# A change to a kernel

A Trainium2 kernel in Tile for eight cores. Each change is traced through the code before it is run; then its result is given, and at the end why.

## The inputs

From the reference program:

~~~python
D_MODEL = 1024
BATCH = 1
SEQ = 512
DEPTH = 2
CHUNK = 64
EPS = 1e-6
NEG_INF = -1e30
N_BRANCH = 3
BR_WIDTH = 512
SGU_BLOCK = 128
SGU_GROUPS = 8
SGU_GROUP_DIM = BR_WIDTH // SGU_GROUPS
MLA_HEADS = 8
MLA_NOPE = 64
MLA_ROPE = 32
MLA_V = 64
MLA_QK = MLA_NOPE + MLA_ROPE
MLA_Q_RANK = 256
MLA_KV_RANK = 128
ROPE_BASE = 10000.0
Q_BLOCK = 128
CA_HEADS = 8
CA_HEAD_DIM = BR_WIDTH // CA_HEADS
LEFT_CHUNKS = 8
BAND = (LEFT_CHUNKS + 1) * CHUNK
REL_CLIP = 128
IN_WIDTHS = (BR_WIDTH, BR_WIDTH, BR_WIDTH,
             MLA_Q_RANK, MLA_KV_RANK, MLA_ROPE, BR_WIDTH,
             BR_WIDTH, BR_WIDTH, BR_WIDTH, BR_WIDTH,
             N_BRANCH * D_MODEL)
D_IN = sum(IN_WIDTHS)
kernel_name = "hybrid_sgu_mla_chunkattn_streaming"
_drawn_inputs = setup_float32
def setup_float32(seed: int = 0) -> dict:
    key = jax.random.key(0)
    ks = jax.random.split(key, 16)
    f32 = jnp.float32
    L, D = DEPTH, D_MODEL
    nrm = lambda k, shape, s: jax.random.normal(k, shape, f32) * s
    return {
        "x": jax.random.normal(ks[0], (BATCH, SEQ, D), f32),
        "w_in": nrm(ks[1], (L, D, D_IN), D ** -0.5),
        "pre_g": 1.0 + nrm(ks[2], (L, D), 0.1),
        "post_g": 1.0 + nrm(ks[3], (L, D), 0.1),
        "sgu_ln_g": 1.0 + nrm(ks[4], (L, BR_WIDTH), 0.1),
        "sgu_ln_b": nrm(ks[5], (L, BR_WIDTH), 0.02),
        "sgu_w": nrm(ks[6], (L, SGU_GROUPS, SGU_BLOCK, SGU_BLOCK), SGU_BLOCK ** -0.5),
        "sgu_b": 1.0 + nrm(ks[7], (L, SGU_GROUPS, SGU_BLOCK), 0.1),
        "mla_q_norm_g": 1.0 + nrm(ks[8], (L, MLA_Q_RANK), 0.1),
        "mla_kv_norm_g": 1.0 + nrm(ks[9], (L, MLA_KV_RANK), 0.1),
        "mla_w_uq": nrm(ks[10], (L, MLA_Q_RANK, MLA_HEADS * MLA_QK), MLA_Q_RANK ** -0.5),
        "mla_w_ukv": nrm(ks[11], (L, MLA_KV_RANK, MLA_HEADS * (MLA_NOPE + MLA_V)), MLA_KV_RANK ** -0.5),
        "ca_rel_bias": nrm(ks[12], (L, CA_HEADS, 2 * REL_CLIP + 1), 0.5),
        "w_branch": nrm(ks[13], (L, N_BRANCH, BR_WIDTH, D), BR_WIDTH ** -0.5),
        "gate_b": nrm(ks[14], (L, N_BRANCH, D), 0.1),
        "w_out": nrm(ks[15], (L, D, D), D ** -0.5),
    }
def setup_float32(seed=0):
    import zlib
    import numpy as np
    out = dict(_drawn_inputs(seed))
    spreads = {}
    factors = {'sgu_ln_b': 4.672, 'mla_q_norm_g': 4.733, 'mla_kv_norm_g': 2.946}
    for name, (base, spread) in spreads.items():
        noise = np.random.default_rng([zlib.crc32(name.encode()), seed]).standard_normal(out[name].shape)
        drawn = base * np.exp(spread * noise) if base else spread * noise
        out[name] = __import__('jax').numpy.asarray(drawn.astype(out[name].dtype))
    for name, factor in factors.items():
        out[name] = (out[name] * factor).astype(out[name].dtype)
    return out
def setup_inputs():
    return {k: jnp.asarray(v).astype(jnp.bfloat16) for k, v in setup_float32(0).items()}
~~~

## The kernel

This version passes the check below. Parts that the changes do not touch are left out, as marked.

~~~python
import numpy as np
import concourse.bass as bass
from concourse.replica_groups import CoreAddress, get_dma_mask_from_physical, logical_to_physical_core_id
from concourse import mybir
BF = mybir.dt.bfloat16
F32 = mybir.dt.float32
H16 = mybir.dt.float16
AF = mybir.ActivationFunctionType
ALU = mybir.AluOpType
AX = mybir.AxisListType
W = ("core_a", "core_b", "hbm")
G = [list(range(8))]
EPS = 1e-6
DEPTH = 4
L = 2
OFF = dict(u=0, v=512, za=1024, lat=1536, zb=1952, q=2464, k=2976, vc=3488, zc=4000, g=4512)
def input_shard_spec():
    return {
        "x": (None, W, None),
        "sgu_w": (None, W, None, None),
        "sgu_b": (None, W, None),
        "sgu_ln_g": (None, W),
        "sgu_ln_b": (None, W),
        "mla_w_uq": (None, None, W),
        "mla_w_ukv": (None, None, W),
        "ca_rel_bias": (None, W, None),
    }
def _consts():
    import ml_dtypes
    bf = ml_dtypes.bfloat16
    eye = np.eye(128, dtype=np.float32)
    anti = eye[::-1].copy()
    mask = np.zeros((128, 128), np.float32)
    mask[:64, 64:] = -1e30
    cb = np.concatenate([eye, anti, mask], axis=1).astype(bf)
    i = np.arange(128)
    pair = (i[:, None] % 64 == i[None, :] % 64).astype(np.float32) / 1024
    inv = (np.float32(10000.0) ** (-np.arange(16, dtype=np.float32) / np.float32(16))).astype(np.float32)
    ang = (np.arange(512, dtype=np.float32)[:, None] * inv[None, :]).astype(np.float32)
    cos, sin = np.cos(ang), np.sin(ang)
    tok = np.concatenate([cos, cos, -sin, sin], axis=1).astype(np.float32)
    ch = (np.concatenate([cos.T, cos.T, -sin.T, sin.T], axis=0) * 96 ** -0.5).astype(np.float32)
    ch = ch.astype(np.float16)
    return cb, pair, tok, ch
def kernel(tc, ins, outs):
    nc = tc.nc
    cb_np, pair_np, tok_np, ch_np = _consts()
    cb_d = nc.inline_tensor(cb_np, name="cst_bf")
    pair_d = nc.inline_tensor(pair_np, name="cst_pair")
    tok_d = nc.inline_tensor(tok_np, name="cst_tok")
    ch_d = nc.inline_tensor(ch_np, name="cst_ch")
    sp = nc.sync
    act = nc.scalar
    dve = nc.vector
    pool_e = nc.gpsimd
# ... lines 56 to 58 left out
    with contextlib.ExitStack() as st:
        st.enter_context(nc.allow_non_contiguous_dma(reason="small strided parameter loads"))
        P = st.enter_context(tc.sbuf_pool(name="persist", bufs=1))
        Wk = st.enter_context(tc.sbuf_pool(name="work", bufs=2))
        W3 = st.enter_context(tc.sbuf_pool(name="work3", bufs=3))
        W1 = st.enter_context(tc.sbuf_pool(name="work1", bufs=1))
        ps_big = st.enter_context(tc.psum_pool(name="ps_big", bufs=2))
        ps_pv = st.enter_context(tc.psum_pool(name="ps_pv", bufs=1))
        ps_s = st.enter_context(tc.psum_pool(name="ps_s", bufs=2))
        ps_pt = st.enter_context(tc.psum_pool(name="ps_pt", bufs=2))
        ps_o = st.enter_context(tc.psum_pool(name="ps_o", bufs=1))
        st.enter_context(tc.manual_schedule(engines={mybir.EngineType.PE, mybir.EngineType.DVE, mybir.EngineType.Activation, mybir.EngineType.Pool, mybir.EngineType.SP}))
        def T(shape, dt, name):
            return P.tile(shape, dt, name=name)
        def big(name, dt=F32, shape=(128, 512)):
            return ps_big.tile(list(shape), dt, name=name, tag="big")
        wz = T([128, 128], BF, "wz")
        dve.memset(wz[:], 0.0)
        x0 = T([128, 512], BF, "x0")
        cb = T([128, 384], BF, "cb")
        pgr = T([16, 128], BF, "pgr")
        pair = T([128, 128], F32, "pair")
# ... lines 81 to 87 left out
        ident, anti, mask = cb[:, 0:128], cb[:, 128:256], cb[:, 256:384]
        half = T([128, 128], BF, "half")
        dve.memset(half[:], 512.0)
        qTc = T([128, 512], H16, "qTc")
        kTc = T([128, 512], H16, "kTc")
        vc = T([128, 4, 128], H16, "vc")
        vm = T([128, 4, 128], H16, "vm")
        vh = T([128, 4, 128], BF, "vh")
        lnb_a = T([128, L, 128], BF, "lnb")
        for t in (qTc[64:128, :], kTc[64:128, :], vc[:, :, 64:128], vm[:, :, 64:128], vh[:, :, 64:128], lnb_a[:, :, 64:128]):
            pool_e.memset(t, 0.0)
        mhalf = T([128, 8], F32, "mhalf")
        dve.memset(mhalf[:], -0.5)
        invn = T([128, 1], F32, "invn")
        dve.memset(invn[0:64, :], 1.0 / 256)
        dve.memset(invn[64:128, :], 1.0 / 128)
        def warm(t, n, cols=512):
            for _ in range(n):
                pe.matmul(t[:, 0:cols], wz[:], wz[:].unsqueeze(1).to_broadcast((128, cols // 128, 128)), start=True, stop=True)
        lat0 = ps_o.tile([128, 512], F32, name="lat", tag="o")
        warm(lat0, 6)
        preg = T([128, L, 8], BF, "preg")
        ident16 = T([128, 128], H16, "ident16")
        w = ins["w_in"]
        wlat, whead, wg, wbr, wout = {}, {}, {}, {}, {}
        par = {}
        chain = []
        hold = []
        def ld(out, in_):
            x = sp.dma_start(out=out, in_=in_)
            while hold:
                tc.add_manual_dep(x.ins, hold.pop().ins.name, mybir.DependencyInfo(mybir.DependencyClass.Sync, mybir.DependencyReason.DATA), reason="weights behind an exchange")
            if len(chain) >= DEPTH:
                tc.add_manual_dep(x.ins, chain[-DEPTH].ins.name, mybir.DependencyInfo(mybir.DependencyClass.Sync, mybir.DependencyReason.DATA), reason="weight queue depth")
            chain.append(x)
            return x
        def load_lat(l):
            wlat[l] = T([128, 8, 416], BF, f"wlat{l}")
            src = w[l, :, OFF["lat"]:OFF["lat"] + 416].rearrange("(k p) c -> p k c", p=128)
            for k in (0, 2, 4, 6):
                ld(wlat[l][:, k:k + 2, :], src[:, k:k + 2, :])
        def load_head(l, names):
            if l not in whead:
                whead[l] = W1.tile([128, 8, 512], BF, name=f"whead{l}", tag=f"whead{l}")
            for nm in names:
                i = ["q", "k", "u", "za", "zb", "zc", "v", "vc"].index(nm)
                ld(whead[l][:, :, i * 64:(i + 1) * 64],
                   w[l, :, bass.ds(pid * 64 + OFF[nm], 64)].rearrange("(k p) c -> p k c", p=128))
        def load_gate(l):
            wg[l] = T([128, 8, 384], BF, f"wg{l}")
            for k in (0, 2, 4, 6):
                ld(wg[l][:, k:k + 2, :], w[l, k * 128:(k + 2) * 128, bass.ds(pid * 384 + OFF["g"], 384)].rearrange("(k p) c -> p k c", p=128))
        def load_br(l, n):
            wbr[l, n] = T([128, 4, 1024], BF, f"wbr{l}_{n}")
            src = ins["w_branch"][l, n].rearrange("(R i1 i0) d -> i1 R i0 d", R=8, i1=4)
            for i1 in range(4):
                ld(wbr[l, n][:, i1, :], src[i1])
        def load_out(l, k0, k1):
            if k0 == 0:
                wout[l] = W1.tile([128, 8, 1024], BF, name="wout")
            for k in range(k0, k1):
                ld(wout[l][:, k, :], ins["w_out"][l, k * 128:(k + 1) * 128, :])
        def sm(name, shape, src, dt=BF):
            t = T(shape, dt, name)
            sp.dma_start(out=t[:], in_=src)
            return t
        load_head(0, ["q", "k"])
        tokcs = T([128, 64], F32, "tokcs")
        sp.dma_start(out=tokcs[64:128, :], in_=tok_d[bass.ds(pid * 64, 64), :])
        scr = nc.dram_tensor("relx", [L, 512], BF)
        rel = ins["ca_rel_bias"]
        sp.dma_start(out=scr[:, 0:257], in_=rel[:, 0, :])
        sp.dma_start(out=scr[:, 257:512].unsqueeze(2), in_=rel[:, 0, 256:257].unsqueeze(2).to_broadcast((L, 255, 1)))
        rc_a = sm("relc", [128, L], rel[:, 0, 256:257].rearrange("l o -> o l").to_broadcast((128, L)))
        rows = T([12, 128], BF, "rows")
        sp.dma_start(out=rows[0:4, :], in_=ins["mla_q_norm_g"].rearrange("l (k p) -> (l k) p", p=128))
        sp.dma_start(out=rows[4:6, :], in_=ins["mla_kv_norm_g"][:, :])
        for i in range(L):
            sp.dma_start(out=rows[6 + 3 * i:9 + 3 * i, :], in_=ins["gate_b"].rearrange("l n d -> l (n d)")[i, bass.ds(pid * 384, 384)].rearrange("(m p) -> m p", p=128))
# ... lines 167 to 175 left out
        def load_hank(l):
            sp.dma_start(out=H_a[:, l, :, :], in_=bass.AP(tensor=scr[:, :].tensor, offset=1 + 512 * l, ap=[[1, 128], [128, 2], [1, 128]]))
        def load_up(l):
            sp.dma_start(out=wuq_a[:, l, :, 0:96], in_=ins["mla_w_uq"][l].rearrange("(k p) c -> p k c", p=128))
            sp.dma_start(out=wukv_a[:, l, :], in_=ins["mla_w_ukv"][l])
        def load_ws(l):
            sp.dma_start(out=ws_a[:, l, :], in_=ins["sgu_w"][l, 0])
        def load_post(l):
            for h in range(2):
                sp.dma_start(out=pg_a[h * 64:(h + 1) * 64, l, :], in_=ins["post_g"][l:l + 1, h * 512:(h + 1) * 512].to_broadcast((64, 512)))
        def load_after(l):
            if l == 0:
# ... lines 188 to 204 left out
                load_out(0, 0, 6)
            else:
                load_head(1, ["u", "za"])
                load_up(1)
# ... lines 209 to 215 left out
        def prep(l):
            d = par[l]
            pt = ps_pt.tile([128, 512], BF, name="pt_ws", tag="pt")
            pe.transpose(pt[:, 0:128], ws_a[:, l], ident)
            wsT = T([128, 128], BF, f"wsT{l}")
            d["wsT"] = wsT
            dve.tensor_copy(wsT[:], pt[:, 0:128])
            pool_e.affine_select(out=wsT[:], in_=wsT[:], pattern=[[1, 128]], compare_op=ALU.is_ge, fill=0.0, base=0, channel_multiplier=-1)
            lngf = T([64, 1], F32, f"lngf{l}")
            pool_e.tensor_copy(lngf[:], lng_a[:, l:l + 1])
            d["lng"] = lngf
        def prep_g(l):
            d = par[l]
            gbh = T([128, 3], F32, f"gbh{l}")
            d["gbh"] = gbh
            pool_e.tensor_scalar(gbh[:], cols_a[:, 6 + 3 * l:9 + 3 * l], 0.5, None, op0=ALU.mult)
        def prep_up(l):
            d = par[l]
            wuq = wuq_a[:, l]
            pool_e.tensor_copy(wuq[:, :, 96:112], wuq[:, :, 80:96])
            pool_e.tensor_copy(wuq[:, :, 112:128], wuq[:, :, 64:80])
            d["wuq"], d["wukv"] = wuq, wukv_a[:, l]
        def prep2(l):
            d = par[l]
            pw = ps_pt.tile([128, 512], F32, name="pw", tag="pt")
            pe.matmul(pw[:, 0:128], lnb_a[:, l], d["wsT"][:], start=True, stop=True)
            B2 = T([64, 128], F32, f"B2{l}")
            dve.tensor_tensor(B2[:], pw[0:64, 0:128], sgb_a[:, l], op=ALU.add)
            d["B2"] = B2
        def prep_lat(l):
            lg = T([128, 4], F32, f"lg{l}")
            pool_e.memset(lg[:], 1.0)
            pool_e.tensor_copy(lg[:, 0:1], cols_a[:, 2 * l:2 * l + 1])
            pool_e.tensor_copy(lg[:, 2:3], cols_a[:, 2 * l + 1:2 * l + 2])
            pool_e.tensor_copy(lg[:, 1:2], cols_a[:, 4 + l:5 + l])
            return lg
        def prep_bias(l):
            pb = ps_pt.tile([128, 512], F32, name="pb_rel", tag="pt")
            for i in range(2):
                pe.matmul(pb[:, i * 128:(i + 1) * 128], H_a[:, l, 1 - i, :], anti, start=True, stop=True)
            bias = T([128, 512], BF, f"bias{l}")
            rcf = T([128, 1], F32, f"rcf{l}")
            pool_e.tensor_copy(rcf[:], rc_a[:, l:l + 1])
            act.activation(bias[:, 0:128], wz[:], AF.Identity, bias=rcf[:])
            act.activation(bias[:, 128:256], wz[:], AF.Identity, bias=rcf[:])
            act.copy(bias[:, 256:512], pb[:, 0:256])
            pool_e.tensor_tensor(bias[:, 384:512], bias[:, 384:512], mask, op=ALU.add)
            return bias
        def rms_small(ss_ap, name):
            tot = ps_s.tile([128, 512], F32, name=f"tot_{name}", tag="s")
            pe.matmul(tot[:, 0:1], pair[:], ss_ap, start=True, stop=True)
            a = Wk.tile([128, 1], F32, name="rms_a")
            dve.tensor_scalar(a[:], tot[:, 0:1], EPS, None, op0=ALU.add)
            r = Wk.tile([128, 1], F32, name="rms_r")
            pool_e.tensor_tensor(r[:], a[:], mhalf[:, 0:1], op=ALU.pow)
            return r
        class Fill:
            def __init__(self):
                self.q = []
            def add(self, fn):
                self.q.append(fn)
            def __call__(self, n):
                for _ in range(min(n, len(self.q))):
                    self.q.pop(0)()
        lgs, biases, fins = {}, {}, []
        def layer_body(l, x_h, x_b, lat):
            H = H16
            xr = [W1.tile([128, 4, 8, 64], BF, name=f"xr{h}", tag=f"xr{h}") for h in range(2)]
            xs = W1.tile([128, 8, 512], H, name="xs", tag="xs")
            xrep = T([128, 8, 64], BF, f"xrep{l}")
            latT = T([128, 3, 8, 64], H, f"latT{l}")
            kT = W1.tile([128, 512], H, name="kT")
            krr = T([128, 512], H, f"krr{l}")
            vsr = T([128, 8, 8], F32, f"vsr{l}")
            gr = T([128, 8, 3, 64], H, f"gr{l}")
            yr = [T([128, 4, 64], BF, f"yr{l}_{n}") for n in range(3)]
            outs_ = [xr[0][:], xr[1][:], xrep[:], latT[:], krr[64:128, :], vsr[:], gr[:]] + [y[:] for y in yr]
            with tc.collective(replica_groups=G, shared_outs=outs_, sems=11) as cc:
                sems = list(cc.sems)
                def send(pairs, **kw):
                    s = sems.pop(0)
                    m = 0
                    for (dst, src), pat in pairs:
                        m += cc.remote_dma_broadcast_einops(dst, src, remote_sem=s, **pat)
                    return lambda: cc.wait_inc(s, m, acquire=[dst for (dst, _), _ in pairs])
                return layer_in(l, x_h, x_b, lat, send, xr, xs, xrep, latT, kT, krr, vsr, gr, yr)
        def layer_in(l, x_h, x_b, lat, send, xr, xs, xrep, latT, kT, krr, vsr, gr, yr):
            H = H16
            xT = [T([128, 4, 64], BF, f"xT{l}_{h}") for h in range(2)]
            pT = [ps_pt.tile([128, 2, 128], BF, name="pT_x", tag="pt") for _ in range(2)]
            for j in range(4):
                pe.transpose(pT[j // 2][:, j % 2, :], x_b[:, j * 128:(j + 1) * 128], ident)
            ss = Wk.tile([128, 1], F32, name="ss")
            junk = W1.tile([128, 512], BF, name="junk")
            act.activation(junk[:], x_b[:], AF.Square, accum_out=ss[:])
            if l == 0:
                pg_ps = ps_s.tile([128, 512], F32, name="pg_ps", tag="s")
                pe.matmul(pg_ps[:, 0:16], pgr[:], ident[0:16, 0:16], start=True, stop=True)
                dve.tensor_copy(preg[:].rearrange("p l k -> p (l k)"), pg_ps[:, 0:16])
            def cols(g):
                dve.tensor_tensor(xT[g][:].rearrange("p (h j) t -> p j h t", h=2),
                                  pT[g][:].rearrange("p j (h t) -> p j h t", h=2),
                                  preg[:, l, :].rearrange("p (h j) -> p j h", h=2)[:, 2 * g:2 * g + 2].unsqueeze(3).to_broadcast((128, 2, 2, 64)), op=ALU.mult)
                return send([((xr[g][:], xT[g][:]), dict(repeat="R p k t -> S p k R t"))])
            w0 = cols(0)
            w1 = cols(1)
            r = rms_small(ss[:], f"x{l}")
            warm(lat, 4)
            if l == 0:
                dve.tensor_copy(ident16[:], ident)
            dgr = Wk.tile([128, 64], BF, name="dgr")
# ... lines 327 to 329 left out
            prp = ps_s.tile([128, 512], F32, name="prp", tag="s")
# ... lines 331 to 334 left out
            xn = W1.tile([128, 512], H, name="xn")
            dve.tensor_scalar(xn[:], x_h[:], r[:], None, op0=ALU.mult)
            w2 = send([((xrep[:], rown[:]), dict(repeat="R p t -> S p R t"))])
            w0()
            w1()
            w2()
            warm(lat, 3 if l else 1)
            xrf = xrep[:].rearrange("p R t -> p (R t)")
            KS = (0, 1, 4, 5, 2, 3, 6, 7)
            def raw(k):
                return xr[(k % 4) // 2][:, (k // 4) * 2 + k % 2].rearrange("p R t -> p (R t)")
            def scale(k, eng=dve):
                eng.tensor_tensor(xs[:, k, :], raw(k), xrf, op=ALU.mult)
            xTn = W1.tile([128, 8, 64], H, name="xTn")
            def own_cols():
                pTn = ps_pt.tile([128, 4, 128], H, name="pT_xn", tag="pt")
                for j in range(4):
                    pe.transpose(pTn[:, j, :], xn[:, j * 128:(j + 1) * 128], ident16[:])
                for h in range(2):
                    dve.tensor_tensor(xTn[:, h * 4:(h + 1) * 4, :], pTn[:, :, h * 64:(h + 1) * 64],
                                      preg[:, l, h * 4:(h + 1) * 4].unsqueeze(2).to_broadcast((128, 4, 64)), op=ALU.mult)
            lc = {}
            def lat_mm():
                for k in range(8):
                    pe.matmul(lat[0:64, 0:256], xTn[:, k, :], wlat[l][:, k, 0:256], start=(k == 0), stop=(k == 7))
                    pe.matmul(lat[64:128, 0:160], xTn[:, k, :], wlat[l][:, k, 256:416], start=(k == 0), stop=(k == 7))
            def lat_1():
                ssl = Wk.tile([128, 1], F32, name="ssl")
# ... lines 363 to 366 left out
                t1 = Wk.tile([128, 32], F32, name="t1")
                t2 = Wk.tile([128, 32], F32, name="t2")
# ... lines 369 to 373 left out
                al = Wk.tile([128, 1], F32, name="al")
                dve.tensor_scalar(al[:], ssl[:], invn[:], EPS, op0=ALU.mult, op1=ALU.add)
                rl = lc["r"] = Wk.tile([128, 1], F32, name="rl")
                pool_e.tensor_tensor(rl[:], al[:], mhalf[:, 0:1], op=ALU.pow)
            def lat_2():
                latn, rl = lc["n"], lc["r"]
                dve.tensor_scalar(latn[0:64, :], lat[0:64, 0:256], rl[0:64], None, op0=ALU.mult)
                dve.tensor_scalar(latn[64:128, 0:128], lat[64:128, 0:128], rl[64:128], None, op0=ALU.mult)
            def lat_3():
                lt = T([128, 4, 64], H, f"lt{l}")
                pL = ps_pt.tile([128, 4, 64], H, name="pL", tag="pt")
                for j in range(2):
                    pe.transpose(pL[:, 2 * j:2 * j + 2, :], lc["n"][:, j * 128:(j + 1) * 128], ident16[:])
                dve.tensor_tensor(lt[:], pL[:], lgs[l][:].unsqueeze(2).to_broadcast((128, 4, 64)), op=ALU.mult)
                wl = send([((latT[:], lt[:, 0:3, :]), dict(repeat="R p j t -> S p j R t")),
                           ((krr[64:128, :], lt[0:64, 3, :]), dict(repeat="R p t -> S p (R t)"))])
                wl()
# ... lines 391 to 399 left out
            rc = ps_s.tile([128, 512], F32, name="rc", tag="s")
            for b in range(4):
                pe.matmul(rc[:, b:b + 1], xrf[:, b * 128:(b + 1) * 128], ident[:, 0:1], start=True, stop=True)
            pv = ps_pv.tile([128, 4, 128], F32, name="pv", tag="pv")
            for b in range(4):
                if b == 1 and l == 0:
                    pcl = ps_s.tile([128, 512], F32, name="pcl", tag="s")
# ... lines 407 to 417 left out
            rcs = Wk.tile([128, 4], F32, name="rcs")
# ... lines 419 to 424 left out
            vsb = W1.tile([128, 4, 64], F32, name="vsb")
            fill = Fill()
            late = []
            def group(name, wt, c0, done, last=False):
                t = {}
                def one(i, k):
                    if i == 0:
                        t["t"] = big(name)
                    pe.matmul(t["t"][:], wt[:, k, c0:c0 + 128], xs[:, k, :], start=(i == 0), stop=(i == 7))
                    if i == 7:
                        late.append(lambda: done(t["t"])) if last else done(t["t"])
                for i, k in enumerate(KS):
                    fill.add(lambda i=i, k=k: one(i, k))
            th = W1.tile([128, 512], H, name="th", tag="th")
            sza = W1.tile([64, 512], BF, name="sza")
            us = W1.tile([64, 512], BF, name="us")
            def done_uz(t):
                act.activation(th[64:128, :], t[64:128, :], AF.Tanh, scale=0.5)
                dve.scalar_tensor_tensor(sza[:], th[64:128, :], 1.0, t[64:128, :], op0=ALU.add, op1=ALU.mult)
                dve.scalar_tensor_tensor(us[:], t[0:64, :], 0.25, sza[:], op0=ALU.mult, op1=ALU.mult)
            th2 = W1.tile([128, 512], H, name="th2", tag="th2")
            sz = W1.tile([128, 512], BF, name="sz")
            def done_zz(t):
                act.activation(th2[:], t[:], AF.Tanh, scale=0.5)
                dve.scalar_tensor_tensor(sz[:], th2[:], 1.0, t[:], op0=ALU.add, op1=ALU.mult)
            gt = W1.tile([128, 3, 512], H, name="gt")
            def done_g(m):
                def f(t):
                    act.activation(gt[:, m, :], t[:], AF.Tanh, scale=0.5, bias=d["gbh"][:, m:m + 1])
                    send([((gr[:, :, m, :], gt[:, m, :]), dict(rearrange="R p (S t) -> S p R t"))])()
                return f
            group("puz", whead[l], 128, done_uz, True)
            group("pzz", whead[l], 256, done_zz, True)
            for m in range(3):
                group("pg", wg[l], m * 128, done_g(m), m == 2)
            ctx = {}
            blk = [0, 1, 2, 3, 3, 2, 1, 0]
            def S(i):
                b = blk[i]
                n = (b + 1) * 128
                s = ps_s.tile([128, 512], F32, name="s", tag="s")
                q_, k_ = (qTc, kTc) if i < 4 else (ctx["qTm"], kT)
                pe.matmul(s[:, 0:n], q_[:, b * 128:(b + 1) * 128], k_[:, 0:n], start=True, stop=False)
                if i < 4:
                    pe.matmul(s[:, 0:n], ident, biases[l][:, (3 - b) * 128:512], start=False, stop=True)
                else:
                    pe.matmul(s[:, b * 128:n], ident, mask, start=False, stop=True)
                nm = Wk.tile([128, 1], F32, name="nm")
                dve.tensor_reduce(nm[:], s[:, 0:n], axis=AX.X, op=ALU.max, negate=True)
                ctx[i] = (s, n, nm)
            def E(i):
                s, n, nm = ctx[i]
                p = W3.tile([128, 512], H, name="p")
                rs = W3.tile([128, 1], F32, name="rs")
                act.activation(p[:, 0:n], s[:, 0:n], AF.Exp, bias=nm[:], scale=1.0, accum_out=rs[:])
                ctx[i] = [p, rs]
            def D(i):
                p, rs = ctx[i]
                rr = Wk.tile([128, 1], F32, name="rr")
                dve.reciprocal(rr[:], rs[:])
                dg = W3.tile([128, 128], H, name="dg")
                dve.tensor_scalar(dg[:], ident, rr[:], None, op0=ALU.mult)
                ctx[i].append(dg)
            def PT(i):
                b = blk[i]
                n = (b + 1) * 128
                p, rs, dg = ctx[i]
                pt = ps_pt.tile([128, 512], F32, name="pt", tag="pt")
                for j in range(b + 1):
                    pe.matmul(pt[:, j * 128:(j + 1) * 128], p[:, j * 128:(j + 1) * 128], dg[:], start=True, stop=True)
                pT = Wk.tile([128, 512], H, name="pT")
                act.copy(pT[:, 0:n], pt[:, 0:n])
                ctx[i] = pT
            def PV(i):
                b = blk[i]
                if i % 4 == 0:
                    ctx["o"] = ps_o.tile([128, 512], F32, name="o", tag="o")
                o, pT = ctx["o"], ctx[i]
                V = vc if i < 4 else vm
                for j in range(b + 1):
                    pe.matmul(o[:, b * 128:(b + 1) * 128], V[:, j, :], pT[:, j * 128:(j + 1) * 128], start=(j == 0), stop=(j == b))
            def up_q():
                pq = ps_pv.tile([128, 512], F32, name="pq", tag="pv")
                for k, slot in ((0, 0), (1, 2)):
                    pe.matmul(pq[:], d["wuq"][:, k, :], latT[:, slot], start=(k == 0), stop=(k == 1))
                pk = ps_o.tile([128, 512], F32, name="pk", tag="o")
                pe.matmul(pk[:], d["wukv"], latT[:, 1], start=True, stop=True)
                ctx["up"] = pq, pk
            def up_q2():
                pq, pk = ctx["up"]
                qTm = ctx["qTm"] = W1.tile([128, 512], H, name="qTm")
                act.mul(qTm[0:64, :], pq[0:64, :], 96 ** -0.5)
                act.copy(kT[0:64, :], pk[0:64, :])
                dve.tensor_tensor(qTm[64:128, :], pq[64:128, :], chcs[64:128, :], op=ALU.mult)
                pool_e.tensor_copy(kT[64:128, :], krr[64:128, :])
            def up_v():
                pvm = ps_pv.tile([128, 4, 128], F32, name="pvm", tag="pv")
                for b in range(4):
                    pe.matmul(pvm[:, b, 0:64], latT[:, 1, 2 * b:2 * b + 2, :], d["wukv"][:, 64:128], start=True, stop=True)
                act.copy(vm[:, :, 0:64], pvm[:, :, 0:64])
            def send_y(n, y):
                send([((yr[n][:], y[:]), dict(rearrange="R (i1 i0) (S t) -> S (R i0) i1 t", sizes=dict(i1=4)))])()
            def stats():
                vst = T([128, 8], F32, f"vst{l}")
                vsq = W1.tile([128, 4, 64], F32, name="vsq", tag="vsq")
                act.activation(vsq[:], vsb[:], AF.Square)
                dve.reduce_sum(vst[:, 0:4], vsb[:], axis=AX.X)
                dve.reduce_sum(vst[:, 4:8], vsq[:], axis=AX.X)
                send([((vsr[:], vst[:]), dict(repeat="R p c -> S p R c"))])()
            def sgu1():
                vs = Wk.tile([128, 8], F32, name="vs")
                dve.reduce_sum(vs[:], vsr[:].rearrange("p R c -> p c R"), axis=AX.X)
                mv = Wk.tile([128, 8], F32, name="mv")
                pool_e.tensor_scalar(mv[:], vs[:], 1.0 / 512, None, op0=ALU.mult)
                m2 = Wk.tile([128, 4], F32, name="m2")
                pool_e.tensor_tensor(m2[:], mv[:, 0:4], mv[:, 0:4], op=ALU.mult)
                va = Wk.tile([128, 4], F32, name="va")
                pool_e.tensor_tensor(va[:], mv[:, 4:8], m2[:], op=ALU.subtract)
                pool_e.tensor_scalar(va[:], va[:], 0.0, EPS, op0=ALU.max, op1=ALU.add)
                vr = Wk.tile([128, 4], F32, name="vr")
                pool_e.tensor_tensor(vr[:], va[:], mhalf[:, 0:4], op=ALU.pow)
                vx = W1.tile([128, 4, 64], F32, name="vx", tag="vsq")
                pool_e.tensor_tensor(vx[:], vsb[:], mv[:, 0:4].unsqueeze(2).to_broadcast((128, 4, 64)), op=ALU.subtract)
                pool_e.tensor_tensor(vh[:, :, 0:64], vx[:], vr[:].unsqueeze(2).to_broadcast((128, 4, 64)), op=ALU.mult)
            def sgu3():
                pm = ps_pv.tile([128, 4, 128], F32, name="pm", tag="pv")
                for b in range(4):
                    pe.matmul(pm[:, b, :], vh[:, b, :], d["wsT"][:], start=True, stop=True)
                ya1 = W1.tile([64, 4, 128], BF, name="ya1", tag="ya1")
                dve.scalar_tensor_tensor(ya1[:], pm[0:64], d["lng"][:], d["B2"][:].unsqueeze(1).to_broadcast((64, 4, 128)), op0=ALU.mult, op1=ALU.add)
                y_a = T([64, 512], BF, f"y_a{l}")
                dve.tensor_tensor(y_a[:], ya1[:].rearrange("p b t -> p (b t)"), us[:], op=ALU.mult)
                send_y(0, y_a)
            def y_attn(n, half):
                y = T([64, 512], BF, f"y{n}_{l}")
                x = dve.scalar_tensor_tensor(y[:], ctx["o"][0:64, :], 0.25, sz[half * 64:(half + 1) * 64, :], op0=ALU.mult, op1=ALU.mult)
                send_y(n, y)
                if n == 1 and l + 1 < L:
                    hold.append(x)
            pbs = {}
            def branch(n):
                def one(dt):
                    if dt == 0:
                        pbs[n] = big("pb", shape=(128, 8, 64))
                    for i1 in range(4):
                        pe.matmul(pbs[n][:, dt, :], wbr[l, n][:, i1, dt * 128:(dt + 1) * 128], yr[n][:, i1, :], start=(i1 == 0), stop=(i1 == 3))
                for dt in range(8):
                    fill.add(lambda dt=dt: one(dt))
            branch(0)
            branch(2)
            for i in range(8):
# ... lines 576 to 592 left out
                if i == 1:
# ... lines 594 to 599 left out
                    if l == L - 1:
                        fin = W1.tile([128, 2, 8, 256], BF, name="fin", tag="whead0")
# ... lines 602 to 628 left out
            PV(5)
            fill(4)
            PV(6)
            fill(1)
            PV(7)
            y_attn(1, 0)
            if l + 1 < L:
                load_out(l, 6, 8)
                load_post(l)
                load_lat(l + 1)
# ... lines 639 to 646 left out
            grf = gr[:].rearrange("p R m t -> p (R m t)")
            mn = {}
            for n in (0, 2):
                mn[n] = W1.tile([128, 512], BF, name=f"mn{n}", tag="th2" if n == 0 else "th")
                dve.scalar_tensor_tensor(mn[n][:], grf[:, n * 512:(n + 1) * 512], 1.0, pbs[n][:].rearrange("p a b -> p (a b)"), op0=ALU.add, op1=ALU.mult)
            m01 = W1.tile([128, 512], BF, name="m01", tag="ya1")
            dve.tensor_tensor(m01[:], mn[0][:], mn[2][:], op=ALU.add)
            po = ps_pv.tile([128, 512], F32, name="po", tag="pv")
            warm(po, 4)
            mT = []
            pb1 = [ps_s.tile([128, 4, 64], F32, name="pb1", tag="s") for _ in range(2)]
            for h in range(2):
# ... lines 659 to 662 left out
            for h in range(2):
                c = slice(h * 256, (h + 1) * 256)
                mn1 = W1.tile([128, 256], BF, name=f"mn1{h}")
                dve.scalar_tensor_tensor(mn1[:], grf[:, 512 + h * 256:512 + (h + 1) * 256], 1.0, pb1[h][:].rearrange("p a b -> p (a b)"), op0=ALU.add, op1=ALU.mult)
                m = T([128, 4, 64], BF, f"mT{l}_{h}")
                dve.tensor_tensor(m[:].rearrange("p a b -> p (a b)"), m01[:, c], mn1[:], op=ALU.add)
                mT.append(m)
            for k in range(8):
                for h in range(2):
                    pe.matmul(po[h * 64:(h + 1) * 64, :], mT[k // 4][:, k % 4, :], wout[l][:, k, h * 512:(h + 1) * 512], start=(k == 0), stop=(k == 7))
            lat = ps_o.tile([128, 512], F32, name="lat", tag="o") if l + 1 < L else None
            junk2 = W1.tile([128, 512], BF, name="junk")
            so = Wk.tile([128, 1], F32, name="so")
            act.activation(junk2[:], po[:], AF.Square, accum_out=so[:])
            tg = W1.tile([128, 512], F32, name="tg")
            dve.tensor_tensor(tg[:, 0:256], po[:, 0:256], d["postg"][:, 0:256], op=ALU.mult)
            if lat is not None:
                warm(lat, 2)
            r = rms_small(so[:], f"o{l}")
            dve.tensor_tensor(tg[:, 256:512], po[:, 256:512], d["postg"][:, 256:512], op=ALU.mult)
            if lat is not None:
                warm(lat, 5)
            xb = T([128, 512], BF, f"xb{l}")
            for h in range(2):
                c = slice(h * 256, (h + 1) * 256)
                dve.scalar_tensor_tensor(xb[:, c], tg[:, c], r[:], x_h[:, c], op0=ALU.mult, op1=ALU.add)
            if l + 1 == L:
                return None, xb, lat
            def make_xf():
                xf = W1.tile([128, 512], F32, name="xf")
                dve.scalar_tensor_tensor(xf[:], tg[:], r[:], x_h[:], op0=ALU.mult, op1=ALU.add)
                return xf
            return make_xf, xb, lat
        xc, xb, lat = x0, x0, lat0
        for l in range(L):
            xc, xb, lat = layer_body(l, xc, xb, lat)
# ... lines 699 to 702 left out
        with tc.collective(replica_groups=G, shared_outs=[fin[:]], sems=2) as cc:
            sems = list(cc.sems)
            for arm in tc.SwitchCoreId([mybir.EngineType.Pool], n=512):
# ... lines 706 to 710 left out
                if rank == 0:
                    cc.wait_entry_barrier(synchronizes=[fin[:]])
                for h in range(2):
                    if rank:
                        cc.remote_dma(fin[:, h, rank, :], xb[:, h * 256:(h + 1) * 256], remote_sem=sems[h], pid=to.pnc, routing_id=arm.pa.rid, dma_engine_mask=masks[rank])
                    else:
                        cc.wait_inc(sems[h], sum(bin(m).count("1") for m in masks[1:]), acquire=[fin[:, h]])
        for c in range(2):
            for h in range(2):
                sp.dma_start(out=ov[:, 1:8, h * 512 + c * 256:h * 512 + (c + 1) * 256], in_=fin[h * 64:(h + 1) * 64, c, 1:8, :])
~~~

## The check

Each version is built for the chip and then run in the instruction-level simulator with its race detector on. The run must end, and the outputs must be finite and agree with the reference within bounds. A version can fail by a data race, a semaphore race, a deadlock, NaN or inf, wrong values, a read of memory that it has not written, or a refusal by the build. The simulator fills memory that was never written with NaN and refuses most reads of bytes that still belong to an earlier tile. Tile gives a tile its slot at its first write; tiles of one tag take their slots in the order in which the code first writes them, while other ready work may be reordered; a deadlock over slots is found when the kernel is built. The race detector takes semaphore waits and drains, with what follows from them, as order. Queue order serves between TensorE's matmuls and transposes, except in the row-tile case below; on another engine it does not order a compute instruction's write after an earlier compute instruction's read, whatever the distance. It also counts as data races, when nothing orders them, two engines on one PSUM bank and 32-partition quadrant, reads included; two matmuls from different row tiles of one tiling mode into one bank and quadrant; and two Pool instructions in which different Q7 cores both read or both write the same 16 partitions, the cores being counted from each operand's start partition. A wait on an engine's compute instruction covers its earlier compute instructions. Most reads of SBUF or PSUM bytes last written under another tensor's name are refused, padding included.

## Change 1, to the kernel above

~~~diff
--- before.py
+++ after.py
@@ -41,10 +41,14 @@
     tok = np.concatenate([cos, cos, -sin, sin], axis=1).astype(np.float32)
     ch = (np.concatenate([cos.T, cos.T, -sin.T, sin.T], axis=0) * 96 ** -0.5).astype(np.float32)
     ch = ch.astype(np.float16)
-    return cb, pair, tok, ch
+    blk = np.arange(512)[None, :] // 128
+    b = np.arange(4)[:, None]
+    far = np.stack([blk == b, blk < b - 1]).astype(np.float16)
+    return cb, pair, tok, ch, far
 def kernel(tc, ins, outs):
     nc = tc.nc
-    cb_np, pair_np, tok_np, ch_np = _consts()
+    cb_np, pair_np, tok_np, ch_np, far_np = _consts()
+    far_d = nc.inline_tensor(far_np, name="cst_far")
     cb_d = nc.inline_tensor(cb_np, name="cst_bf")
     pair_d = nc.inline_tensor(pair_np, name="cst_pair")
     tok_d = nc.inline_tensor(tok_np, name="cst_tok")
@@ -94,6 +98,7 @@
         vm = T([128, 4, 128], H16, "vm")
         vh = T([128, 4, 128], BF, "vh")
         lnb_a = T([128, L, 128], BF, "lnb")
+        far = T([128, 512], H16, "far")
         for t in (qTc[64:128, :], kTc[64:128, :], vc[:, :, 64:128], vm[:, :, 64:128], vh[:, :, 64:128], lnb_a[:, :, 64:128]):
             pool_e.memset(t, 0.0)
         mhalf = T([128, 8], F32, "mhalf")
@@ -158,7 +163,10 @@
         rel = ins["ca_rel_bias"]
         sp.dma_start(out=scr[:, 0:257], in_=rel[:, 0, :])
         sp.dma_start(out=scr[:, 257:512].unsqueeze(2), in_=rel[:, 0, 256:257].unsqueeze(2).to_broadcast((L, 255, 1)))
-        rc_a = sm("relc", [128, L], rel[:, 0, 256:257].rearrange("l o -> o l").to_broadcast((128, L)))
+        rc_a = T([128, L], BF, "relc")
+        sp.dma_start(out=rc_a[64:68, :], in_=rel[:, 0, 256:257].rearrange("l o -> o l").to_broadcast((4, L)))
+        sp.dma_start(out=qTc[64:68, :], in_=far_d[0])
+        sp.dma_start(out=far[64:68, :], in_=far_d[1])
         rows = T([12, 128], BF, "rows")
         sp.dma_start(out=rows[0:4, :], in_=ins["mla_q_norm_g"].rearrange("l (k p) -> (l k) p", p=128))
         sp.dma_start(out=rows[4:6, :], in_=ins["mla_kv_norm_g"][:, :])
@@ -202,7 +210,7 @@
                 load_br(0, 1)
                 load_ws(1)
                 load_hank(1)
-                load_out(0, 0, 6)
+                load_out(0, 0, 4)
             else:
                 load_head(1, ["u", "za"])
                 load_up(1)
@@ -253,17 +261,17 @@
             pb = ps_pt.tile([128, 512], F32, name="pb_rel", tag="pt")
             for i in range(2):
                 pe.matmul(pb[:, i * 128:(i + 1) * 128], H_a[:, l, 1 - i, :], anti, start=True, stop=True)
-            bias = T([128, 512], BF, f"bias{l}")
+            bias = T([128, 256], BF, f"bias{l}")
             rcf = T([128, 1], F32, f"rcf{l}")
-            pool_e.tensor_copy(rcf[:], rc_a[:, l:l + 1])
-            act.activation(bias[:, 0:128], wz[:], AF.Identity, bias=rcf[:])
-            act.activation(bias[:, 128:256], wz[:], AF.Identity, bias=rcf[:])
-            act.copy(bias[:, 256:512], pb[:, 0:256])
-            pool_e.tensor_tensor(bias[:, 384:512], bias[:, 384:512], mask, op=ALU.add)
+            pool_e.tensor_copy(rcf[64:68], rc_a[64:68, l:l + 1])
+            pool_e.tensor_scalar(kTc[64:68, :], far[64:68, :], rcf[64:68], None, op0=ALU.mult)
+            act.copy(bias[:], pb[:, 0:256])
+            pool_e.tensor_tensor(bias[:, 128:256], bias[:, 128:256], mask, op=ALU.add)
             return bias
         def rms_small(ss_ap, name):
             tot = ps_s.tile([128, 512], F32, name=f"tot_{name}", tag="s")
-            pe.matmul(tot[:, 0:1], pair[:], ss_ap, start=True, stop=True)
+            for i, a in enumerate(ss_ap):
+                pe.matmul(tot[:, 0:1], pair[:], a, start=(i == 0), stop=(i == len(ss_ap) - 1))
             a = Wk.tile([128, 1], F32, name="rms_a")
             dve.tensor_scalar(a[:], tot[:, 0:1], EPS, None, op0=ALU.add)
             r = Wk.tile([128, 1], F32, name="rms_r")
@@ -278,9 +286,9 @@
                 for _ in range(min(n, len(self.q))):
                     self.q.pop(0)()
         lgs, biases, fins = {}, {}, []
-        def layer_body(l, x_h, x_b, lat):
+        def layer_body(l, x_h, x_b, lat, xq):
             H = H16
-            xr = [W1.tile([128, 4, 8, 64], BF, name=f"xr{h}", tag=f"xr{h}") for h in range(2)]
+            xr = [W1.tile([128, 2, 8, 64], BF, name=f"xr{h}", tag=f"xr{h}") for h in range(4)]
             xs = W1.tile([128, 8, 512], H, name="xs", tag="xs")
             xrep = T([128, 8, 64], BF, f"xrep{l}")
             latT = T([128, 3, 8, 64], H, f"latT{l}")
@@ -289,8 +297,8 @@
             vsr = T([128, 8, 8], F32, f"vsr{l}")
             gr = T([128, 8, 3, 64], H, f"gr{l}")
             yr = [T([128, 4, 64], BF, f"yr{l}_{n}") for n in range(3)]
-            outs_ = [xr[0][:], xr[1][:], xrep[:], latT[:], krr[64:128, :], vsr[:], gr[:]] + [y[:] for y in yr]
-            with tc.collective(replica_groups=G, shared_outs=outs_, sems=11) as cc:
+            outs_ = [x[:] for x in xr] + [xrep[:], latT[:], krr[64:128, :], vsr[:], gr[:]] + [y[:] for y in yr]
+            with tc.collective(replica_groups=G, shared_outs=outs_, sems=13) as cc:
                 sems = list(cc.sems)
                 def send(pairs, **kw):
                     s = sems.pop(0)
@@ -298,28 +306,36 @@
                     for (dst, src), pat in pairs:
                         m += cc.remote_dma_broadcast_einops(dst, src, remote_sem=s, **pat)
                     return lambda: cc.wait_inc(s, m, acquire=[dst for (dst, _), _ in pairs])
-                return layer_in(l, x_h, x_b, lat, send, xr, xs, xrep, latT, kT, krr, vsr, gr, yr)
-        def layer_in(l, x_h, x_b, lat, send, xr, xs, xrep, latT, kT, krr, vsr, gr, yr):
+                return layer_in(l, x_h, x_b, lat, xq, send, xr, xs, xrep, latT, kT, krr, vsr, gr, yr)
+        def layer_in(l, x_h, x_b, lat, xq, send, xr, xs, xrep, latT, kT, krr, vsr, gr, yr):
             H = H16
-            xT = [T([128, 4, 64], BF, f"xT{l}_{h}") for h in range(2)]
-            pT = [ps_pt.tile([128, 2, 128], BF, name="pT_x", tag="pt") for _ in range(2)]
-            for j in range(4):
-                pe.transpose(pT[j // 2][:, j % 2, :], x_b[:, j * 128:(j + 1) * 128], ident)
-            ss = Wk.tile([128, 1], F32, name="ss")
-            junk = W1.tile([128, 512], BF, name="junk")
-            act.activation(junk[:], x_b[:], AF.Square, accum_out=ss[:])
+            xT = [T([128, 2, 64], BF, f"xT{l}_{j}") for j in range(4)]
+            pT, got = {}, []
+            def turn(j):
+                if xq is not None:
+                    xq(j * 128, (j + 1) * 128)
+                pT[j] = ps_pt.tile([128, 128], BF, name="pT_x", tag="pt")
+                pe.transpose(pT[j][:], x_b[:, j * 128:(j + 1) * 128], ident)
+            def cols(j):
+                dve.tensor_tensor(xT[j][:], pT[j][:].rearrange("p (h t) -> p h t", h=2),
+                                  preg[:, l, :].rearrange("p (h j) -> p j h", h=2)[:, j].unsqueeze(2).to_broadcast((128, 2, 64)), op=ALU.mult)
+                got.append(send([((xr[j][:], xT[j][:]), dict(repeat="R p k t -> S p k R t"))]))
+            turn(0)
+            turn(1)
             if l == 0:
                 pg_ps = ps_s.tile([128, 512], F32, name="pg_ps", tag="s")
                 pe.matmul(pg_ps[:, 0:16], pgr[:], ident[0:16, 0:16], start=True, stop=True)
                 dve.tensor_copy(preg[:].rearrange("p l k -> p (l k)"), pg_ps[:, 0:16])
-            def cols(g):
-                dve.tensor_tensor(xT[g][:].rearrange("p (h j) t -> p j h t", h=2),
-                                  pT[g][:].rearrange("p j (h t) -> p j h t", h=2),
-                                  preg[:, l, :].rearrange("p (h j) -> p j h", h=2)[:, 2 * g:2 * g + 2].unsqueeze(3).to_broadcast((128, 2, 2, 64)), op=ALU.mult)
-                return send([((xr[g][:], xT[g][:]), dict(repeat="R p k t -> S p k R t"))])
-            w0 = cols(0)
-            w1 = cols(1)
-            r = rms_small(ss[:], f"x{l}")
+            cols(0)
+            turn(2)
+            cols(1)
+            turn(3)
+            cols(2)
+            cols(3)
+            ss = Wk.tile([128, 1], F32, name="ss")
+            junk = W1.tile([128, 512], BF, name="junk")
+            act.activation(junk[:], x_b[:], AF.Square, accum_out=ss[:])
+            r = rms_small([ss[:]], f"x{l}")
             warm(lat, 4)
             if l == 0:
                 dve.tensor_copy(ident16[:], ident)
@@ -335,14 +351,14 @@
             xn = W1.tile([128, 512], H, name="xn")
             dve.tensor_scalar(xn[:], x_h[:], r[:], None, op0=ALU.mult)
             w2 = send([((xrep[:], rown[:]), dict(repeat="R p t -> S p R t"))])
-            w0()
-            w1()
+            for f in got:
+                f()
             w2()
             warm(lat, 3 if l else 1)
             xrf = xrep[:].rearrange("p R t -> p (R t)")
-            KS = (0, 1, 4, 5, 2, 3, 6, 7)
+            KS = (0, 4, 1, 5, 2, 6, 3, 7)
             def raw(k):
-                return xr[(k % 4) // 2][:, (k // 4) * 2 + k % 2].rearrange("p R t -> p (R t)")
+                return xr[k % 4][:, k // 4].rearrange("p R t -> p (R t)")
             def scale(k, eng=dve):
                 eng.tensor_tensor(xs[:, k, :], raw(k), xrf, op=ALU.mult)
             xTn = W1.tile([128, 8, 64], H, name="xTn")
@@ -450,8 +466,11 @@
             gt = W1.tile([128, 3, 512], H, name="gt")
             def done_g(m):
                 def f(t):
-                    act.activation(gt[:, m, :], t[:], AF.Tanh, scale=0.5, bias=d["gbh"][:, m:m + 1])
+                    x = act.activation(gt[:, m, :], t[:], AF.Tanh, scale=0.5, bias=d["gbh"][:, m:m + 1])
                     send([((gr[:, :, m, :], gt[:, m, :]), dict(rearrange="R p (S t) -> S p R t"))])()
+                    if m == 2 and l == 0:
+                        hold.append(x)
+                        load_out(0, 4, 6)
                 return f
             group("puz", whead[l], 128, done_uz, True)
             group("pzz", whead[l], 256, done_zz, True)
@@ -466,7 +485,8 @@
                 q_, k_ = (qTc, kTc) if i < 4 else (ctx["qTm"], kT)
                 pe.matmul(s[:, 0:n], q_[:, b * 128:(b + 1) * 128], k_[:, 0:n], start=True, stop=False)
                 if i < 4:
-                    pe.matmul(s[:, 0:n], ident, biases[l][:, (3 - b) * 128:512], start=False, stop=True)
+                    m = min(n, 256)
+                    pe.matmul(s[:, n - m:n], ident, biases[l][:, 256 - m:256], start=False, stop=True)
                 else:
                     pe.matmul(s[:, b * 128:n], ident, mask, start=False, stop=True)
                 nm = Wk.tile([128, 1], F32, name="nm")
@@ -555,9 +575,14 @@
                 y_a = T([64, 512], BF, f"y_a{l}")
                 dve.tensor_tensor(y_a[:], ya1[:].rearrange("p b t -> p (b t)"), us[:], op=ALU.mult)
                 send_y(0, y_a)
-            def y_attn(n, half):
-                y = T([64, 512], BF, f"y{n}_{l}")
-                x = dve.scalar_tensor_tensor(y[:], ctx["o"][0:64, :], 0.25, sz[half * 64:(half + 1) * 64, :], op0=ALU.mult, op1=ALU.mult)
+            def y_attn(n, half, parts=(1, 0, 512)):
+                if parts[0] == 0 or n == 2:
+                    ctx["y", n] = T([64, 512], BF, f"y{n}_{l}")
+                y = ctx["y", n]
+                c = slice(*parts[1:])
+                x = dve.scalar_tensor_tensor(y[:, c], ctx["o"][0:64, c], 0.25, sz[half * 64:(half + 1) * 64, c], op0=ALU.mult, op1=ALU.mult)
+                if parts[0] == 0:
+                    return
                 send_y(n, y)
                 if n == 1 and l + 1 < L:
                     hold.append(x)
@@ -570,6 +595,15 @@
                         pe.matmul(pbs[n][:, dt, :], wbr[l, n][:, i1, dt * 128:(dt + 1) * 128], yr[n][:, i1, :], start=(i1 == 0), stop=(i1 == 3))
                 for dt in range(8):
                     fill.add(lambda dt=dt: one(dt))
+            grf = gr[:].rearrange("p R m t -> p (R m t)")
+            mn = {}
+            def merge(n, m):
+                if n not in mn:
+                    mn[n] = W1.tile([128, 512], BF, name=f"mn{n}", tag="th2" if n == 0 else "th")
+                c0 = (m - 8 * n) % 3
+                dve.scalar_tensor_tensor(mn[n][:].rearrange("p (c t) -> p c t", c=8)[:, c0::3, :],
+                                         gr[:].rearrange("p R m t -> p (R m) t")[:, n * 8 + c0:n * 8 + 8:3, :], 1.0,
+                                         pbs[n][:, c0::3, :], op0=ALU.add, op1=ALU.mult)
             branch(0)
             branch(2)
             for i in range(8):
@@ -629,9 +663,13 @@
             PV(5)
             fill(4)
             PV(6)
+            y_attn(1, 0, (0, 128, 512))
             fill(1)
             PV(7)
-            y_attn(1, 0)
+            y_attn(1, 0, (1, 0, 128))
+            fill(len(fill.q) - 8)
+            merge(0, 0)
+            merge(0, 1)
             if l + 1 < L:
                 load_out(l, 6, 8)
                 load_post(l)
@@ -644,15 +682,14 @@
             fill(100)
             if l + 1 < L:
                 prep2(l + 1)
-            grf = gr[:].rearrange("p R m t -> p (R m t)")
-            mn = {}
-            for n in (0, 2):
-                mn[n] = W1.tile([128, 512], BF, name=f"mn{n}", tag="th2" if n == 0 else "th")
-                dve.scalar_tensor_tensor(mn[n][:], grf[:, n * 512:(n + 1) * 512], 1.0, pbs[n][:].rearrange("p a b -> p (a b)"), op0=ALU.add, op1=ALU.mult)
+            for m in range(3):
+                merge(2, m)
+                if m == 1:
+                    merge(0, 2)
             m01 = W1.tile([128, 512], BF, name="m01", tag="ya1")
             dve.tensor_tensor(m01[:], mn[0][:], mn[2][:], op=ALU.add)
-            po = ps_pv.tile([128, 512], F32, name="po", tag="pv")
-            warm(po, 4)
+            po = [ps_pv.tile([128, 512], F32, name="po", tag="pv"), ps_pt.tile([128, 512], F32, name="po1", tag="pt")]
+            warm(po[0], 2)
             mT = []
             pb1 = [ps_s.tile([128, 4, 64], F32, name="pb1", tag="s") for _ in range(2)]
             for h in range(2):
@@ -667,35 +704,41 @@
                 m = T([128, 4, 64], BF, f"mT{l}_{h}")
                 dve.tensor_tensor(m[:].rearrange("p a b -> p (a b)"), m01[:, c], mn1[:], op=ALU.add)
                 mT.append(m)
-            for k in range(8):
-                for h in range(2):
-                    pe.matmul(po[h * 64:(h + 1) * 64, :], mT[k // 4][:, k % 4, :], wout[l][:, k, h * 512:(h + 1) * 512], start=(k == 0), stop=(k == 7))
-            lat = ps_o.tile([128, 512], F32, name="lat", tag="o") if l + 1 < L else None
             junk2 = W1.tile([128, 512], BF, name="junk")
-            so = Wk.tile([128, 1], F32, name="so")
-            act.activation(junk2[:], po[:], AF.Square, accum_out=so[:])
             tg = W1.tile([128, 512], F32, name="tg")
-            dve.tensor_tensor(tg[:, 0:256], po[:, 0:256], d["postg"][:, 0:256], op=ALU.mult)
+            so = []
+            lat = None
+            for c in range(2):
+                for k in range(8):
+                    for h in range(2):
+                        pe.matmul(po[c][h * 64:(h + 1) * 64, 0:256], mT[k // 4][:, k % 4, :], wout[l][:, k, h * 512 + c * 256:h * 512 + (c + 1) * 256], start=(k == 0), stop=(k == 7))
+                cs = slice(c * 256, (c + 1) * 256)
+                so.append(Wk.tile([128, 1], F32, name=f"so{c}"))
+                act.activation(junk2[:, cs], po[c][:, 0:256], AF.Square, accum_out=so[c][:])
+                if c == 0:
+                    dve.tensor_tensor(tg[:, cs], po[c][:, 0:256], d["postg"][:, cs], op=ALU.mult)
+            if l + 1 < L:
+                lat = ps_o.tile([128, 512], F32, name="lat", tag="o")
+                warm(lat, 2)
+            r = rms_small([x[:] for x in so], f"o{l}")
+            dve.tensor_tensor(tg[:, 256:512], po[1][:, 0:256], d["postg"][:, 256:512], op=ALU.mult)
             if lat is not None:
-                warm(lat, 2)
-            r = rms_small(so[:], f"o{l}")
-            dve.tensor_tensor(tg[:, 256:512], po[:, 256:512], d["postg"][:, 256:512], op=ALU.mult)
-            if lat is not None:
-                warm(lat, 5)
+                warm(lat, 4)
             xb = T([128, 512], BF, f"xb{l}")
-            for h in range(2):
-                c = slice(h * 256, (h + 1) * 256)
-                dve.scalar_tensor_tensor(xb[:, c], tg[:, c], r[:], x_h[:, c], op0=ALU.mult, op1=ALU.add)
+            def xb_cols(c0, c1):
+                dve.scalar_tensor_tensor(xb[:, c0:c1], tg[:, c0:c1], r[:], x_h[:, c0:c1], op0=ALU.mult, op1=ALU.add)
             if l + 1 == L:
-                return None, xb, lat
+                xb_cols(0, 256)
+                xb_cols(256, 512)
+                return None, xb, lat, None
             def make_xf():
                 xf = W1.tile([128, 512], F32, name="xf")
                 dve.scalar_tensor_tensor(xf[:], tg[:], r[:], x_h[:], op0=ALU.mult, op1=ALU.add)
                 return xf
-            return make_xf, xb, lat
-        xc, xb, lat = x0, x0, lat0
+            return make_xf, xb, lat, xb_cols
+        xc, xb, lat, xq = x0, x0, lat0, None
         for l in range(L):
-            xc, xb, lat = layer_body(l, xc, xb, lat)
+            xc, xb, lat, xq = layer_body(l, xc, xb, lat, xq)
         fin = fins[0]
         ov = outs[0][0].rearrange("(R t) c -> t R c", R=8)
         for h in range(2):
~~~

### Trace

1. Hunks in order.
 a. `_consts` gains `far`, shape (2, 4, 512) fp16, inlined as `cst_far`.
 b. New persistent tile `far` [128, 512] H16; only rows 64:68 are written.
 c. `rc_a` shrinks to rows 64:68; DMAs go into `qTc[64:68]` and `far[64:68]`.
 d. `load_out(0, 0, 6)` becomes `(0, 0, 4)`; blocks 4 and 5 move to `done_g`.
 e. `prep_bias`: bias is 256 wide; Pool writes `kTc[64:68]`.
 f. `rms_small` takes a list.
 g. Four `xr` tiles and tags, `sems=13`, `turn`/`cols` per 128 columns, new `KS` and `raw`.
 h. `S` adds bias on the last 256 columns only.
 i. `y_attn` in two parts; `merge` replaces two whole gate merges.
 j. `po` becomes two banks (tags `pv`, `pt`); `so` two tiles; writing of `xb` is deferred through `xb_cols`.

2. Far bias values. Row b of `far_np[0]` is 1 for queries of block b; row b of `far_np[1]` is 1 for key blocks below b-1. The matmul over `qTc`, `kTc` therefore adds rc for query block 3 and key blocks 0 and 1, for query block 2 and key block 0, and nothing for 1 and 0. The old `bias[:, (3-b)*128:512]` gave rc in quarters 0 and 1, which for b=3 are blocks 0 and 1, and for b=2 only quarter 1, block 0. The new bias matmul: b=0 has n=128, m=128, `bias[:, 128:256]` (diagonal with mask); b=1 has m=256 on 0:256; b=3 has n=512, columns 256:512. All agree. A bf16 rc of about 0.5 is exact in fp16 for normal values. The second matmul covers fewer columns than the first; columns left alone keep the first sum, and the Trainium skill's PSUM page says the last-matmul flag has no observable effect.

3. Who writes the rows first? `qTc[64:128]` and `kTc[64:128]` get `pool_e.memset`, later in code the DMA writes `qTc[64:68]` and Pool writes `kTc[64:68]`; the tracked write-after-write orders them. Rows 68:128 stay zero. `far` and `rc_a` are read only at 64:68, both loaded there by printed DMAs. `rcf[64:68]` is written, then read as a scalar, in tracked order. Q7 cores: the memset starts at 64, so core 0 has 64..79; the `tensor_scalar` starts at 64, core 0 again. No clash. Every operand is in SBUF, which Pool may touch.

4. Does layer 1's `prep_bias` overwrite `kTc[64:68]` while layer 0 still needs it? `kTc` is one tile for both layers, `bias{l}` was one per layer, so a call before S(0..3) of layer 0 would give wrong values in layer 0. Tile orders the accesses as written in code, so there would be no race, only a wrong value. The call sites of `prep_bias` are left out. The printed neighbour, `prep2(l + 1)`, comes after `fill(100)`, past all `S`. This stays open and cannot count as a finding.

5. `load_out(0, 4, 6)` in `done_g`. `k0` is 4, so `wout[0]` must already exist from `load_after(0)`, whose call site is left out. `done_g(2)` is the `last=True` one, run through `late`. `hold.append(x)` holds the Tanh instruction; the next `ld` adds a wait of SP on it. Could SP block something that the Tanh needs? The Tanh needs pg2's matmuls, thus `wg[0]` and `xs`; the load of `wg` would have to be printed after this one in SP order, but pg2's matmuls already read it in code. No cycle. Blocks 4 and 5 are loaded before the `po` matmuls read them.

6. `rms_small`: both calls pass lists; two [128,1] matmuls with start at i=0, stop at the last, in one column of `tot`. The loop name `a` is rebound afterwards, harmlessly.

7. Sends and semaphores. Old: two `cols`, xrep, lat, vsr, three gates, three y = 11. New: four `cols`, so 13. It matches `sems=13`. Each semaphore carries one `send` and one `wait_inc`, so no two `send` calls share a wait. The loop `for f in got` waits on all four.

8. Shapes. `xT[j]` is [128, 2, 64], h then t; `xr[j]` [128, 2, 8, 64]. Channel chunk k is h*4+j; `raw(5)` is `xr[1][:, 1]`, h=1, j=1. `preg` indexed `[:, j]` gives [128, 2], columns j and 4+j. Correct; k=0, 7 also agree. `KS` is a permutation of 0..7, so start and stop fall on its ends. Bytes of `xr`: four times 2 KiB, as before; `far` adds 1024 and the two biases give back 1024.

9. Slots of tag `pt`, bufs 2: turn(0), turn(1) fill both; cols(0) reads before turn(2) takes that slot; cols(1) before turn(3). In layer 0 the `pg_ps` matmul precedes turn(2) on PE, and `preg` is copied before cols(0) on DVE. turn(2) waiting for cols(0) therefore cannot block `preg`. No deadlock.

10. Layer 1: `xq` writes `xb` for columns 0:128 before turn(0), and so on to 384:512 before turn(3); the Square of all 512 comes after. `xb_cols` closes over layer 0's `tg`, `r`, `x_h`. Is `r` still live? Tag `rms_r` has two slots: x0, o0, then x1 takes x0's slot; o0 is untouched for `make_xf`. `tg` is next written at the end of layer 1.

11. `y_attn(1, ...)`: blk[4..7] is 3, 2, 1, 0, so after PV(6) columns 128:512 are complete. The first part makes the tile, the second sends. PV(7) writes columns 0:128 of the same bank and quadrants that DVE reads; both go through tile `o`, and Tile serialises two engines on one bank of a tensor. PV(7)'s start clears bits, not data. For n=2, parts[0] is 1, it makes its tile and sends at once.

12. `merge`: c0=(m-8n)%3. n=0: 0, 1, 2. n=2: m=0 gives 2, m=1 gives 0, m=2 gives 1; chunk 16+2=18 has 18%3=0, right. Lengths: c0=0 and 1 give three, c0=2 gives two, on both sides. All of mn[0] (m=0, 1, then 2) and mn[2] are written before `m01`. One PSUM input per instruction.

13. Is `pbs[0]` complete at `merge(0, 0)`? `fill(len(fill.q) - 8)` leaves the eight items of `branch(2)`, the last printed adds, so branch(0) is done; a negative count would run nothing, with branch(0) already done. It needs `yr[0]`, sent by `sgu3`, whose call is left out. `pbs[2]` has the other `big` bank, so later matmuls do not meet DVE's reads.

14. `po`: po[0] in tag `pv`, po[1] in `pt`; eight banks in all remain. For each c, h=0 writes partitions 0:64, h=1 writes 64:128, quadrants apart, K=128, so no differing row tiles and each start clears only its own half. `warm` touches po[0] before its groups start. ACT and DVE both read po[0], a tracked pair in one tile. po[1] is read by ACT then DVE, both coded before layer 1's turn(0); turn(1) at worst waits for these.

15. Return tuples have four items on both paths and the loop unpacks four. `lat = None` is set after every use of the closures over `lat`.

16. Weighing: no printed line fails. The riskiest new access is Pool's write of the shared `kTc[64:68]`; for layer 0 it is closed by the tracked memset and by `biases[l]` being required in `S`, while the position of layer 1's call is unseen. If that is wrong, values differ. The forecast is that the version passes.

Verdict before the run: it passes the check (chance of passing: 77 in 100).

### Result

The version passed the check.

## Why change 1 passed

A near version read memory that it had not written, or went out of bounds:

~~~text
concourse.bass_interp.WorkerFailure: Worker process crashed during simulation: 1 (exit code 1), 3 (exit code 1), 4 (exit code 1), 5 (exit code 1), 6 (exit code 1), 7 (exit code 1), 8 (exit code 1)
Worker 1 raised RuntimeError: Attempt to read data for psum tensor pb_706 (id: 42) accessed memory that's potentially conflicting with
- pg_601 (line 78, id: 32)
~~~

From that version to this one:

~~~diff
--- before.py
+++ after.py
@@ -668,4 +668,5 @@
             PV(7)
             y_attn(1, 0, (1, 0, 128))
+            fill(len(fill.q) - 8)
             merge(0, 0)
             merge(0, 1)
~~~

The exposed place is `merge(0, 0)` and `merge(0, 1)`. Together they read chunks 0, 3, 6 and 1, 4, 7 of `pbs[0]`, earlier than the old merge, which stood after `fill(100)` had emptied the queue. `branch(0)` queues eight items, one per chunk, and `branch(2)` queues eight more behind them. `fill(len(fill.q) - 8)` leaves at most the last eight, so every chunk of `pbs[0]` has its matmuls before the merges in code.

Tile orders accesses as the code writes them; it cannot make a read depend on a write issued later. The near version lacked only this line. Its `pbs[0]` tile existed, since the lookup worked and a program was built, but some chunks were still queued. The message shows this: a read of `pb_706` met bytes of `pg_601`. With two `big` slots and the order puz, pzz, pg, pg, pg, pb, pb, the first `pb` takes the slot of the second `pg`, so `pg_601` is likely that one; the message does not say which of the two merges read it. The deciding rule, that most reads of bytes last written under another tensor's name are refused, comes from the check, and the message reports it.

The third chunk set and `merge(2, m)` come after `fill(100)`. A chip run of the near version was not run.

The trace in hindsight. Step 13 decided it: it asked whether `pbs[0]` was complete and closed it with `fill(len(fill.q) - 8)`, the line the near version lacked. Step 16 instead ranked the `kTc[64:68]` write as riskiest.

Step 7 is false in "The loop `for f in got` waits on all four": `wait_inc` there only declares the counts and executes nothing; later accesses to the acquired `xr` buffers wait. The 11 and 13 sends, the bytes in step 8 and the modulo values in step 12 recount correctly.

Step 4 left the layer 1 `prep_bias` call open, since the call is left out; the passing run settles that values hold. Steps 5 and 13 also rested on left-out calls (`late`, `sgu3`).

To carry over. When a read of an accumulator is moved ahead of the point where a deferred work queue is emptied, count which queued items produce the chunks it reads, and check that a line issues them all before the read.
